# A change to a kernel

A Trainium2 kernel in raw Bass. Each change is traced through the code before it is run; then its result is given, and at the end why.

## The inputs

From the reference program:

~~~python
D_MODEL = 1024
BATCH = 1
SEQ = 512
DEPTH = 1
NSA_HEADS = 16
NSA_KV_GROUPS = 4
NSA_Q_PER_GROUP = NSA_HEADS // NSA_KV_GROUPS
NSA_HEAD_DIM = 64
CMP_BLOCK = 32
CMP_STRIDE = 16
CMP_HIDDEN = 4 * NSA_HEAD_DIM
SEL_BLOCK = 64
SEL_TOPK = 8
WINDOW = 512
Q_BLOCK = 64
SSM_D_INNER = 2 * D_MODEL
SSM_HEAD_DIM = 64
SSM_HEADS = SSM_D_INNER // SSM_HEAD_DIM
SSM_GROUPS = 4
SSM_STATE = 128
SSM_CONV = 4
SSM_CHUNK = 128
FFN_HIDDEN = 2816
FFN_CONV = 3
Q_W = NSA_HEADS * NSA_HEAD_DIM
KV_W = NSA_KV_GROUPS * NSA_HEAD_DIM
NSA_GATE_W = 3 * NSA_HEADS
SSM_BC_W = SSM_GROUPS * SSM_STATE
SSM_XBC_W = SSM_D_INNER + 2 * SSM_BC_W
IN_SIZES = (Q_W, KV_W, KV_W, KV_W, KV_W, KV_W, KV_W, NSA_GATE_W, SSM_D_INNER, SSM_XBC_W, SSM_HEADS, D_MODEL, D_MODEL)
IN_W = Q_W + 6 * KV_W + NSA_GATE_W + SSM_D_INNER + SSM_XBC_W + SSM_HEADS + 2 * D_MODEL
EPS = 1e-6
NEG_INF = -1e30
kernel_name = 'hybrid_nsa_ssd_convglu_block'
~~~

The reference program's inputs, by name, type and shape:

~~~text
x: float32 [1, 512, 1024]
norm1_w: float32 [1, 1024]
w_in: float32 [1, 1024, 9808]
nsa_q_gain: float32 [1, 64]
nsa_k_gain: float32 [1, 3, 64]
cmp_pe_k: float32 [1, 32, 64]
cmp_pe_v: float32 [1, 32, 64]
cmp_wk1: float32 [1, 2048, 256]
cmp_wk2: float32 [1, 256, 64]
cmp_wv1: float32 [1, 2048, 256]
cmp_wv2: float32 [1, 256, 64]
ssm_conv_w: float32 [1, 4, 3072]
ssm_conv_b: float32 [1, 3072]
ssm_dt_bias: float32 [1, 32]
ssm_a_log: float32 [1, 32]
ssm_d: float32 [1, 32]
ssm_norm_w: float32 [1, 2048]
w_proj_a: float32 [1, 1024, 1024]
w_proj_b: float32 [1, 2048, 1024]
w_out: float32 [1, 1024, 1024]
norm2_w: float32 [1, 1024]
ffn_w_up: float32 [1, 1024, 5632]
ffn_conv_w: float32 [1, 3, 5632]
ffn_conv_b: float32 [1, 5632]
ffn_w_down: float32 [1, 2816, 1024]
~~~

## The kernel

This version passes the check below. Parts that the changes do not touch are left out, as marked.

~~~python
from contextlib import ExitStack
import concourse.bass as bass
from concourse import mybir
F32 = mybir.dt.float32
F32R = mybir.dt.float32r
I32 = mybir.dt.int32
ALU = mybir.AluOpType
ACT = mybir.ActivationFunctionType
AX = mybir.AxisListType
ds = bass.ds
P = 128
T = 512
NT = T // P
D = 1024
KD = D // P
G = 4
R = 4
DH = 64
NH = G * R
NC = (T - 32) // 16 + 1
# ... lines 21 to 33 left out
CW, CB_, QG, KG = 0, 96, 120, 121
FW01, PEK, PEV = 0, 88, 104
FW2, FBI, N1, N2, SN = 0, 44, 88, 96, 104
PRE_BLOCKS = 13
GROUP_BLOCKS = 14
GATE_BLOCKS = 2 * KD
EARLY_GATES = 8
U_GRP = B_GRP = PRE_BLOCKS
U_GAT = B_GAT = PRE_BLOCKS + G * GROUP_BLOCKS
# ... lines 43 to 47 left out
OB, OC, OQ, OZ, OX = 0, 1, 2, 6, 10
# ... lines 49 to 54 left out
    before = [v for v in range(u) if slot_of(v) == slot_of(u)]
# ... lines 56 to 71 left out
        self.eng, self.sem, self.k = eng, sem, 0
# ... lines 73 to 77 left out
def program(nc, io, out, spill):
    with ExitStack() as ctx:
# ... lines 80 to 83 left out
        def sem(name):
            return ctx.enter_context(nc.semaphore(name))
# ... lines 86 to 96 left out
        pcol = sb("pcol", [P, 3, P])
# ... lines 98 to 170 left out
        zs = sb("zs", [P, NT, T], c=ph1)
        piece_a = sb("piece_a", [P, 2 * WID], c=ph1)
        piece_b = sb("piece_b", [P, 2 * WID], c=ph1)
        pT = [sb(f"pT_{n}", [P, WID], F32R, ph1) for n in ("hi", "lo")]
# ... lines 175 to 181 left out
        ystage = cols_e(2, 4).rearrange("p (b t) -> p b t", b=4)
# ... lines 183 to 197 left out
        yT = [sb("yT_hi", [P, 24, T], F32R, ph2), sb("yT_lo", [P, 24, T], F32R, ph2)]
# ... lines 199 to 216 left out
        tb = [bank("t0"), bank("t1")]
        s0, s1, s2, ob = bank("s0"), bank("s1"), bank("s2"), bank("ob")
        w_loaded = [sem("w_loaded0"), sem("w_loaded1")]
        w_hi, w_lo, mm_done, g_rel = sem("w_hi"), sem("w_lo"), sem("mm_done"), sem("g_rel")
        quad_rows = sem("quad_rows")
        x_loaded = [sem(f"x_loaded{i}") for i in range(NT)]
        n_loaded, pc_fill, pc_copied = sem("n_loaded"), sem("pc_fill"), sem("pc_copied")
        p_loaded, c_loaded, cst_ready, pe_added = (sem(n) for n in ("p_loaded", "c_loaded", "cst_ready", "pe_added"))
        const_ready, prow_zero = sem("const_ready"), sem("prow_zero")
        t_fill, t_rel = sem("t_fill"), sem("t_rel")
        act_seq, dve_seq, pool_seq = sem("act_seq"), sem("dve_seq"), sem("pool_seq")
        x_rstd, sumsq, xT_fill, h_hi, h_lo = (sem(n) for n in ("x_rstd", "sumsq", "xT_fill", "h_hi", "h_lo"))
        xn_ready = [sem(f"xn_ready{i}") for i in range(NT)]
        sp_in, sp_exp, sp_u, sp_ln, ea_log, adt_ready = (sem(n) for n in (
            "sp_in", "sp_exp", "sp_u", "sp_ln", "ea_log", "adt_ready"))
        hid_ready, kc_ready, gates_ready = (sem(n) for n in ("hid_ready", "kc_ready", "gates_ready"))
        r_hi, r_lo, kcs_hi = sem("r_hi"), sem("r_lo"), sem("kcs_hi")
        tokn_ready, gcopy_ready, vcg_ready = sem("tokn_ready"), sem("gcopy_ready"), sem("vcg_ready")
        v_hi, v_lo, pT_hi, pcT_hi = (sem(n) for n in ("v_hi", "v_lo", "pT_hi_done", "pcT_hi_done"))
        o_half, o_fold, hb_ready, cb_ready = sem("o_half"), sem("o_fold"), sem("hb_ready"), sem("cb_ready")
        c_fill, c_rel, tap_done, xd_ready = sem("c_fill"), sem("c_rel"), sem("tap_done"), sem("xd_ready")
# ... lines 238 to 244 stand in the diff
            "am_ready", "seg_fill", "seg_exp", "m_ready", "ymm"))
        am_lo, adt_split, qk_rooted, pcT_lo = sem("am_lo"), sem("adt_split"), sem("qk_rooted"), sem("pcT_lo")
        xdt_made, sq_summed = sem("xdt_made"), sem("sq_summed")
        xdt_ready, state_ready, yz_ready, ysq_done, yn_rstd, yn_ready = (sem(n) for n in (
            "xdt_ready", "state_ready", "yz_ready", "ysq_done", "yn_rstd", "yn_ready"))
        bar = [sem("phase1_over"), sem("phase2_over")]
        y_loaded = [sem(f"y_loaded{i}") for i in range(6)]
        yT_hi, yT_lo, xr_loaded = sem("yT_hi_done"), sem("yT_lo_done"), sem("xr_loaded")
        mrg_ready, m_hi, m_lo = sem("mrg_ready"), sem("m_hi"), sem("m_lo")
        x1T_fill, h2_hi, h2_lo, rrow_fill, rrow_ready = (sem(n) for n in (
            "x1T_fill", "h2_hi", "h2_lo", "rrow_fill", "rrow_ready"))
        x1_ready, x1_sumsq, x1_rstd, o_ready = (sem(n) for n in ("x1_ready", "x1_sumsq", "x1_rstd", "o_ready"))
# ... lines 257 to 271 stand in the diff
        x1T_banks = (s0, s1, s2, ob)
        xT_banks = (s0, s1, s2, ob, tb[1], gb[1], tb[0], s0)
        def gate_tile(s):
# ... lines 275 to 281 left out
        def x_unit(g, q):
            if q >= 4:
                return U_GRP + GROUP_BLOCKS * g + (OB, OC)[q - 4]
# ... lines 285 to 313 left out
        def _(sp):
            def load(u, parts):
                if u >= 2:
                    sp.wait_ge(w_lo, u - 1)
# ... lines 318 to 332 left out
            for slot in range(2):
                for r0, src, n in rows_of(slot):
                    sp.dma_start(prow[r0:r0 + n, slot, :], src).then_inc(p_loaded, 16)
            for half in range(2):
                cols = slice(DH * half, DH * (half + 1))
                sp.dma_start(prow[QG:QG + 1, 0, cols], io["nsa_q_gain"]).then_inc(p_loaded, 16)
                sp.dma_start(prow[KG:KG + 3, 0, cols], io["nsa_k_gain"][0]).then_inc(p_loaded, 16)
            for q, name in enumerate(("ssm_dt_bias", "ssm_a_log")):
                sp.dma_start(drow[:, q, :], io[name].broadcast_to((P, SH))).then_inc(p_loaded, 16)
            sp.dma_start(drow[:, 2, :], io["ssm_d"].broadcast_to((P, SH))).then_inc(c_loaded, 16)
            halves(2, w_in_cols(C_KC + P))
            halves(3, w_in_cols(C_KC + 2 * P))
            def compressor(tiles, names):
                for tile, name in zip(tiles, names):
                    sp.dma_start(tile[:, :, :], io[name][0].rearrange("(k p) n -> p k n", p=P)).then_inc(c_loaded, 16)
# ... lines 348 to 357 left out
            def heads_rows(u, g, q):
                rows = slice(2 * P * q, 2 * P * (q + 1))
                dst = wide(wraw[u % 2])
                qw = io["w_in"][0, rows, C_Q + 256 * g:C_Q + 256 * (g + 1)]
                kv = io["w_in"][0, rows, C_KS:C_KS + 4 * 256].rearrange("(k p) (s n) -> p k s n", p=P, s=4)
# ... lines 363 to 369 left out
            def gate_unit(s):
                halves(s + (U_GAT - EARLY_GATES), w_in_cols(s * P + C_GA))
# ... lines 372 to 375 left out
            x_in(7, 0, 0)
            qkv(8, 0, 2)
# ... lines 378 to 383 stand in the diff
                halves(u0 + OC, w_in_cols(g * P + C_C))
                for b in range(4):
                    if g < G - 1:
                        heads_rows(u0 + OQ + b, g + 1, b)
                    else:
# ... lines 389 to 394 stand in the diff
                    else:
                        halves(u0 + OX + q, w_in_cols((4 + q) * P + C_GA))
            for s in range(EARLY_GATES, EARLY_GATES + 5):
                gate_unit(s)
            def y_rows(i):
                sp.dma_start(yT[1][:, 4 * i:4 * i + 4, :].bitcast(F32),
                             spill[4 * i:4 * i + 4].rearrange("k p t -> p k t")).then_inc(y_loaded[i], 16)
            sp.wait_ge(bar[0], 2)
# ... lines 403 to 409 stand in the diff
                    y_rows(0)
                y_rows(s - EARLY_GATES - 4)
# ... lines 412 to 422 left out
            sp.wait_ge(bar[1], 2)
            sp.wait_ge(mm_done, U_OUT)
            for i in range(NT):
                sp.dma_start(xres[:, i, :], x_v[:, i, :]).then_inc(xr_loaded, 16)
# ... lines 427 to 434 left out
            def store(n):
                h, i = n // NT, n % NT
                sp.wait_ge(o_ready, n + 1)
                sp.dma_start(out_v[:, i, D // 2 * h:D // 2 * (h + 1)], otile[i][:, :]).then_inc(out_done[i], 16)
# ... lines 439 to 444 left out
            for half in range(2):
                sp.wait_ge(o_ready, 2 * NT + half)
# ... lines 447 to 449 left out
            for i in range(NT):
                sp.wait_ge(out_done[i], 48 if i == NT - 1 else 32)
# ... lines 452 to 510 left out
        def _(pe):
# ... lines 512 to 514 left out
            def transposes(tau, par, pieces):
                fill(tau)
                for dst, src in pieces:
                    n = src.shape[0]
                    last = nc.tensor.transpose(dst, src, ident[0:n, 0:n])
                last.then_inc(t_fill, 1)
            def ktile(par, slot, kk, movs, k, last):
                hi, lo = movs[0][:, k, :], movs[1][:, k, :]
# ... lines 523 to 611 left out
            def block_of(u, between=None):
                gemm(u, u % 2, [(u, 8)], hT, between)
# ... lines 614 to 671 left out
            for g in range(G):
# ... lines 673 to 675 left out
                u0 = U_GRP + GROUP_BLOCKS * g
                def comp_scores(tiles):
                    pe.wait_ge(gcopy_ready, g + 1)
                    pe.wait_ge(r_lo, g * 6 + 8)
                    tau, par = T_(K_CS)
                    if tiles[0]:
                        fill(tau)
                    for i in tiles:
                        for r in range(R):
                            o = (i % 2 * R + r) * 64
                            ins = nc.tensor.matmul((tb[par] if i >= 2 else ob)[:, o:o + 64], qs[r][:, P * i:P * (i + 1)],
                                                   kcg[:, :, :].rearrange("p a c -> p (a c)"), start=True, stop=True)
                    if tiles[0]:
                        ins.then_inc(t_fill, 1)
                    else:
                        ins.then_inc(c_fill, 1)
                def scores(n):
                    r, br = n // 2, n % 2
                    for q, (bk, tiles) in enumerate(((s0, (3,)), (s1, (2,)), (s2, (1, 0)))):
                        if n:
                            pe.wait_ge(s_rel, g * SG + (3 * (n - 1) + q + 1))
                        for i in tiles:
                            o = 256 if i == 0 else 0
                            w = P * (i + 1)
                            for k in (khh[br], kll[br]):
                                ins = nc.tensor.matmul(bk[:, o:o + w], qs[r][:, P * i:P * (i + 1)], k[:, 0:w],
                                                       start=k is khh[br], stop=k is kll[br])
                        ins.then_inc(s_fill, 1)
                def weighted_values(n):
# ... lines 705 to 710 left out
                    for j in range(NT):
                        pe.wait_ge(t_rel, tau_of(g, K_UNIT[n] + min(j, 2)) + 1)
# ... lines 713 to 717 left out
                    if br:
                        pe.wait_ge(vcg_ready, g + 1)
                        pe.wait_ge(t_rel, tau_of(g, K_CMP + 1) + 1)
# ... lines 721 to 723 left out
                def first_scores():
                    pe.wait_ge(r_lo, g * 6 + 5)
                    pe.wait_ge(pc_copied, 1)
# ... lines 727 to 742 stand in the diff
                        scores(n + 1)
                    def comp_transposes():
                        pe.wait_ge(pc_ready, g + 1)
                        for q in range(2):
                            tau, par = T_(K_CMP + q)
# ... lines 748 to 750 left out
                    def p_transposes(ms):
                        pe.wait_ge(p_ready, g * 8 + (n + 1))
                        for m in ms:
                            tau, par = T_(K_UNIT[n] + m)
                            transposes(tau, par, [(tb[par][:, offT[j] - offT[m] + P * (i - j):offT[j] - offT[m] + P * (i - j + 1)],
                                                   prob[n % 2][:, off[i] + P * j:off[i] + P * (j + 1)])
                                                  for j in PIECES[m] for i in range(j, NT)])
                    at = {0: (2, 5), 7: (5, 7)}.get(n, (3, 6))
# ... lines 759 to 766 stand in the diff
                    if n >= 4 or g < G - 1:
                        quad_window(u, n % 4, between)
                    else:
                        block_of(u, between)
                def xz_transposes(c):
                    pe.wait_ge(xc_ready, g * 2 + 1)
                    tau, par = T_(K_XZ + c)
                    transposes(tau, par, [(tb[par][:, P * b:P * (b + 1)], xcx[:, b, P * c:P * (c + 1)])
                                          for b in range(4)])
                block_of(u0 + OX, {2: lambda: weighted_values(7), 3: lambda: xz_transposes(0), 4: lambda: xz_transposes(1),
# ... lines 777 to 796 left out
                def states(c):
                    tau, par = T_(K_ST + c)
                    pe.wait_ge(t_rel, tau_of(g, K_BT + 1) + 1)
# ... lines 800 to 804 left out
                def step(k):
# ... lines 806 to 821 left out
                    if k % 2 == 1 and k < 7:
                        cc = c + 1
                        tau, par = T_(K_YO + c)
# ... lines 825 to 827 left out
                                         start=True, stop=True).then_inc(t_fill, 1)
                block_of(u0 + OX + 2, {0: lambda: step(0), 2: lambda: step(1), 4: lambda: step(2), 6: lambda: step(3)})
# ... lines 830 to 838 stand in the diff
                block_of(U_GAT + b)
            for m2 in range(KD // 2):
# ... lines 841 to 845 left out
            def wide_unit(u, rows, k0, banks, first, last, acc):
                pe.wait_ge(w_lo, u + 1)
                w, wl = wide(whi[slot_of(u)]), wide(wlo[slot_of(u)])
                for i in range(NT):
                    for kk in range(2):
                        hi, lo = (t[:, k0 + kk, P * i:P * (i + 1)] for t in rows)
                        start, stop = first and kk == 0, last and kk == 1
                        nc.tensor.matmul(banks[i][:, :], hi, w[:, kk, :], start=start, stop=False)
                        nc.tensor.matmul(banks[i][:, :], hi, wl[:, kk, :], start=False, stop=False)
# ... lines 855 to 908 left out
        def _(act):
            seq = Count(act, act_seq)
            def hi(u):
                v = last_in_slot(u)
                if v is not None:
                    if quad_rows_over(v):
                        act.wait_ge(quad_rows, quad_rows_over(v))
                    else:
                        act.wait_ge(mm_done, blocks_done(v))
                act.wait_ge(w_loaded[u % 2], loads_to(u))
                nc.scalar.activation(whi[slot_of(u)][:, :, :], wraw[u % 2][:, :, :], ACT.Copy).then_inc(w_hi, 1)
            def t_wait(tau):
                act.wait_ge(t_fill, tau + 1)
            def h_high(k):
                act.wait_ge(xT_fill, k + 1)
                nc.scalar.activation(hT[0][:, k, :], xT_banks[k][:, :], ACT.Copy,
                                     scale=pcol[:, 2, N1 + k:N1 + k + 1]).then_inc(h_hi, 1)
# ... lines 926 to 954 left out
            def stack_tokens(b):
# ... lines 956 to 958 left out
                for half in range(2):
# ... lines 960 to 962 left out
                    ins_ = nc.scalar.activation(cst[q][DH:P, gg, :], rows_[:, 1:T:2], ACT.Copy)
# ... lines 964 to 966 left out
            def evac_x(g, q, following=True):
                u = x_unit(g, q)
                act.wait_ge(mm_done, u + 1)
                if g:
                    act.wait_ge(conv_done, 6 * g)
                nc.scalar.activation(raw_tile(q), gb[u % 2][:, :], ACT.Copy).then_inc(g_rel, 1)
                if following:
                    hi(u + 3)
# ... lines 975 to 979 left out
            def evac_tokens(u, h, keys):
# ... lines 981 to 984 left out
                if keys:
                    ins_ = nc.scalar.activation(sq_k[:, :, 2 * h:2 * h + 2, :], src[:, :, :, 0:DH], ACT.Square)
                else:
                    ins_ = nc.scalar.activation(sq[:, :, 2 * h:2 * h + 2, :], src, ACT.Square)
                ins_.then_inc(g_rel, 1)
# ... lines 990 to 995 left out
            nc.scalar.activation(spt[0][:, :, :], tb[1][:, :].rearrange("p (i n) -> p i n", i=NT)[:, :, 48:80],
                                 ACT.Copy).then_inc(t_rel, 1)
# ... lines 998 to 1010 left out
            act.sem_inc(t_rel, 1)
            evac_x(0, 0)
            t_wait(3)
            nc.scalar.activation(hid[:, :, 0:NW], tb[1][:, :].rearrange("p (q n) -> p q n", q=4)[:, :, 0:NW],
                                 ACT.Copy).then_inc(t_rel, 1)
            t_wait(4)
            nc.scalar.activation(kv_c[:, :, :, :].rearrange("p q g d -> p (q g d)"), tb[0][0:NC, :], ACT.Copy).then_inc(t_rel, 1)
# ... lines 1018 to 1020 left out
            nc.scalar.activation(dec[:, :, :, :].rearrange("p q i h -> p (q i h)"), tb[1][:, 0:384], ACT.Exp).then_inc(t_rel, 1)
            evac_x(0, 1)
            evac_x(0, 2)
            t_wait(6)
            nc.scalar.activation(kcT[:, :, 0:NC], tb[0][:, 0:P].rearrange("p (g c) -> p g c", g=G)[:, :, 0:NC], ACT.Copy,
                                 scale=pcol[:, 0, KG:KG + 1]).then_inc(t_rel, 1)
            act.wait_ge(t_rel, TP)
            nc.scalar.activation(kcs[:, 0, :, :], kcT[:, :, :], ACT.Copy).then_inc(kcs_hi, 1)
# ... lines 1029 to 1035 stand in the diff
                                         scale=slopes[:, g * R + r:g * R + r + 1]).then_inc(cb_ready, 1)
            def spill_to(kt, src, stored):
                act.dma_start(spill[ds(kt, 1)].rearrange("a p t -> p (a t)"), src).then_inc(stored, 16)
            def y_square(g, c):
                act.wait_ge(yz_ready, g * 4 + (c + 1))
                if c:
                    act.wait_ge(ysq_done, g * 4 + c)
                nc.scalar.activation(junk[:, :], zs[:, c, :], ACT.Square, accum_out=stat[:, c:c + 1]).then_inc(ysq_done, 1)
            def y_scale(g):
# ... lines 1045 to 1060 stand in the diff
            def value_high(br):
                nc.scalar.activation(vst[:, br, :, 0, :], tokq[:, 2 + br, :, DH:P], ACT.Copy).then_inc(v_hi, 1)
            for g in range(G):
                u0 = U_GRP + GROUP_BLOCKS * g
                def T_(k):
                    tau = tau_of(g, k)
                    return tau, tau % 2
                ROUND_END = {0: (3,), 2: (4, 5), 3: (6,), 4: (7,), 6: (8, 9), 7: (10,)}
                def evac_gate(u, dst):
                    act.wait_ge(mm_done, u + 1)
                    nc.scalar.activation(dst, gb[u % 2][:, :], ACT.Copy).then_inc(g_rel, 1)
                    hi(u + 3)
                def evac_heads(i):
                    u = u0 + OQ + i
                    act.wait_ge(mm_done, u + 1)
                    src = gb[u % 2][:, :].rearrange("p (b n) -> p b n", b=4)
                    nc.scalar.activation(tokq[:, :, i, :], src, ACT.Copy)
                    nc.scalar.activation(sq[:, :, i, :], src[:, 0:2, :], ACT.Square)
                    nc.scalar.activation(sq_k[:, :, i, :], src[:, 2:4, 0:DH], ACT.Square).then_inc(g_rel, 1)
# ... lines 1080 to 1085 stand in the diff
                        evac_z(2 * (n // 2 - 2) + i)
                    elif g < G - 1:
                        if n == 1 and i == 0:
                            act.wait_ge(v_lo, g * 2 + 2)
                        evac_heads(2 * (n // 2) + i)
                def evac_block(n):
                    if n == 0:
                        act.wait_ge(v_lo, g * 2 + 2)
                    u = u0 + OQ + n
                    act.wait_ge(mm_done, u + 1)
                    nc.scalar.activation(gate_tile(n), gb[u % 2][:, :], ACT.Copy).then_inc(g_rel, 1)
                def evac_late(q):
                    if g < G - 1:
                        evac_x(g + 1, q)
                    else:
                        act.wait_ge(conv_done, G * 6)
                        evac_gate(u0 + OX + q, gate_tile(4 + q))
                def heads_high(e, g=g):
                    gain = HEADS[e][1]
                    tau = tau_of(g, K_BACK + e)
                    par = tau % 2
                    t_wait(tau)
                    if e in (1, 2):
                        nc.scalar.activation(khh[e - 1][:, :], tb[par][:, :], ACT.Copy,
                                             scale=pcol[:, 0, gain:gain + 1]).then_inc(r_hi, 1)
                    else:
                        r = 0 if e == 0 else 2
                        for rows in (slice(0, DH), slice(DH, P)):
                            nc.scalar.activation(qs[r + rows.start // DH][rows, :], tb[par][rows, :], ACT.Copy,
                                                 scale=pcol[rows, 0, gain:gain + 1]).then_inc(r_hi, 1)
# ... lines 1116 to 1132 left out
                def out_half(r):
# ... lines 1134 to 1137 left out
                    nc.scalar.activation(obuf[r // 2][to:to + DH, :], ob[fr:fr + DH, :], ACT.Copy).then_inc(o_half, 1)
                def o_out(pair):
                    act.wait_ge(o_fold, g * R + (2 * pair + 2))
                    spill_to(g * 2 + pair, obuf[pair][:, :], o_stored[pair])
                def exps(n, tiles=(3, 2, 1, 0)):
                    for i in tiles:
                        act.wait_ge(s_rel, g * SG + (3 * n + {3: 0, 2: 1, 1: 2, 0: 2}[i] + 1))
                        o, w = off[i], P * (i + 1)
                        nc.scalar.activation(prob[n % 2][:, o:o + w], sneg[n % 2][:, o:o + w], ACT.Exp, scale=-1.0,
                                             bias=negmx[n % 2][:, i:i + 1],
                                             accum_out=rsum[n % 2][:, i:i + 1]).then_inc(p_exp, 1)
                def am_low(k):
# ... lines 1150 to 1153 left out
                    for h in range(4):
                        e = g * SE + 4 * (k % 2) + h
                        ins_ = nc.scalar.activation(amask_lo[k % 2][:, h, :], tri_le[:, :], ACT.Copy,
                                                    scale=adtr[:, 1, k // 2, e:e + 1].bitcast(F32))
                    ins_.then_inc(am_lo, 1)
# ... lines 1159 to 1166 stand in the diff
                        act.wait_ge(conv_done, g * 6 + 4)
                        nc.scalar.activation(xcx[:, :, :], xcx[:, :, :], ACT.Silu).then_inc(xc_ready, 1)
                    if n in (2, 4, 6):
# ... lines 1170 to 1174 left out
                    for j in range(3):
                        tau, par = T_(K_UNIT[n] + j)
                        w = piece_w[j]
                        t_wait(tau)
                        if n > 0 and j == 0:
                            act.wait_ge(pv_done, g * 8 + n)
                        nc.scalar.activation(pT[0][:, offT[j]:offT[j] + w], tb[par][:, 0:w], ACT.Copy).then_inc(pT_hi, 1)
# ... lines 1182 to 1191 stand in the diff
                            act.wait_ge(c_sub, g + 1)
                            nc.scalar.activation(cs3, cs3, ACT.Exp).then_inc(c_exp, 1)
                    if n == 1:
                        for q in range(2):
                            tau, par = T_(K_CMP + q)
                            t_wait(tau)
                            for half in range(2):
                                rows = slice(DH * half, DH * (half + 1))
                                nc.scalar.activation(pcT[half][rows, 256 * q:256 * (q + 1)], tb[par][rows, 0:256],
                                                     ACT.Copy).then_inc(pcT_hi, 1)
                    if n == 0:
                        exps(1)
                    elif n < 7:
# ... lines 1205 to 1209 left out
                    elif n % 2:
                        evac_tile(n, 1)
                    for q in ROUND_END.get(n, ()):
                        hi(u0 + OQ + q)
                    if n == 2 and g < G - 1:
                        comp_bias(g + 1)
                act.wait_ge(g_rel, u0 + OX)
                nc.scalar.activation(zs[:, :, :], zs[:, :, :], ACT.Silu).then_inc(z_ready, 1)
# ... lines 1218 to 1222 left out
                for c in range(NT):
                    tau, par = T_(K_XZ + c)
                    t_wait(tau)
                    if c == 2:
                        t_wait(tau_of(g, K_XZ + 3))
                    nc.scalar.activation(xd[c], tb[par][:, :], ACT.Copy).then_inc(t_rel, 1)
# ... lines 1229 to 1231 left out
                act.wait_ge(t_rel, tau_of(g, K_BT))
                for q in range(2):
                    tau, par = T_(K_BT + q)
                    t_wait(tau)
                    nc.scalar.activation(Bt[:, 2 * q:2 * q + 2, :].rearrange("p c n -> p (c n)"), tb[par][:, 0:256],
                                         ACT.Copy).then_inc(t_rel, 1)
                def seg_e(k):
                    act.wait_ge(seg_fill, g * 8 + (k + 1))
                    if k >= 2:
                        act.wait_ge(ymm, g * 8 + (k - 1))
                    nc.scalar.activation(Ldec[k % 2][:, :, :].rearrange("p h n -> p (h n)"), (s1, s2)[k % 2][:, :],
# ... lines 1243 to 1249 stand in the diff
                    tau, par = T_(K_ST + c)
                    t_wait(tau)
                    dst = state[:, 0, :] if c == 0 else stc[:, c - 1, :]
                    nc.scalar.activation(dst, tb[par][:, :], ACT.Copy).then_inc(t_rel, 1)
# ... lines 1254 to 1267 left out
                        y_square(g, (k - 3) // 2)
                    if k == 5:
                        evac_late(2)
# ... lines 1271 to 1278 stand in the diff
            act.wait_ge(bar[0], 2)
            act.wait_ge(mm_done, U_GAT + 2)
            act.wait_ge(g_rel, B_GAT + 2)
            for s in range(EARLY_GATES + 2, GATE_BLOCKS):
                u = U_GAT - EARLY_GATES + s
                act.wait_ge(mm_done, u + 1)
                nc.scalar.activation(gate_tile(s), gb[u % 2][:, :], ACT.Sigmoid).then_inc(g_rel, 1)
                hi(u + 3)
                early = {2: chan[:, :, :], 4: sg[:, 0:2, :]}
                if s - EARLY_GATES in early:
                    part = early[s - EARLY_GATES]
                    nc.scalar.activation(part, part, ACT.Sigmoid).then_inc(gates_ready, 1)
# ... lines 1291 to 1298 stand in the diff
                    u = U_MRG + 3 * m
                    act.wait_ge(mm_done, u + 1)
                    act.wait_ge(mrg_ready, m * 2 + 2)
                    nc.scalar.activation(pj[:, 0, :], gb[B_MRG % 2][:, :], ACT.Copy).then_inc(g_rel, 1)
                    if m == 1:
                        nc.scalar.activation(xraw[:, :, :], xraw[:, :, :], ACT.Sigmoid).then_inc(gates_ready, 1)
                    hi(u + 3)
                    hi(u + 4)
                    act.wait_ge(mm_done, u + 3)
                    nc.scalar.activation(pj[:, 1, :], gb[(B_MRG + 1) % 2][:, :], ACT.Copy).then_inc(g_rel, 1)
                    hi(u + 5)
                    act.wait_ge(mrg_ready, m * 2 + 4)
                    nc.scalar.activation(mT[0][:, ds(m, 1), :].rearrange("p a t -> p (a t)"), hstage[j][:, :],
                                         ACT.Copy).then_inc(m_hi, 1)
# ... lines 1313 to 1322 left out
            def h2_high(k):
                act.wait_ge(x1T_fill, k + 1)
                nc.scalar.activation(h2T[0][:, k, :], x1T_banks[k % 4][:, :], ACT.Copy,
                                     scale=pcol[:, 2, N2 + k:N2 + k + 1]).then_inc(h2_hi, 1)
# ... lines 1327 to 1364 left out
        def _(dve):
            seq = Count(dve, dve_seq)
            V = nc.vector
            def rsqrt(dst, src, n, scale, last=None):
# ... lines 1369 to 1375 left out
                for it in range(3):
# ... lines 1377 to 1382 left out
                    ins_ = V.scalar_tensor_tensor(out_, a, 1.5, y, ALU.add, ALU.mult)
# ... lines 1384 to 1425 left out
            def conv(g, q):
# ... lines 1427 to 1430 left out
                for s in range(1, 4):
                    if s > 1:
                        seq.fence()
                    ins_ = V.scalar_tensor_tensor(y_[:, s:T], x_[:, 0:T - s], w[3 - s], y_[:, s:T], ALU.mult, ALU.add)
# ... lines 1435 to 1525 left out
            def value_consts(g):
                for r in range(R):
                    seq.done(V.tensor_copy(vcg[g % 2][32 * r:32 * r + NC, r, :, :], vc_all[:, g, :, :].bitcast(F32)))
                    low = 32 * ((r + 2) % R)
                    ins_ = V.tensor_copy(vcg[g % 2][low:low + NC, r, 0, :], vc_all[:, g, 0, :].bitcast(F32))
# ... lines 1531 to 1549 left out
            for g in range(G):
                u0 = U_GRP + GROUP_BLOCKS * g
                def T_(k):
                    return tau_of(g, k)
                def rel(k):
                    dve.wait_ge(t_rel, T_(k) + 1)
# ... lines 1556 to 1579 left out
                def ttr(n):
                    r = n // 2
                    dve.wait_ge(hb_ready, g * R + r + 1)
                    for q, (bk, tiles) in enumerate(((s0, (3,)), (s1, (2,)), (s2, (1, 0)))):
                        dve.wait_ge(s_fill, g * SG + (3 * n + q + 1))
                        for i in tiles:
                            o, w = 256 if i == 0 else 0, P * (i + 1)
                            ins_ = V.tensor_tensor_reduce(sneg[n % 2][:, off[i]:off[i] + w], bk[:, o:o + w],
# ... lines 1588 to 1596 left out
                for half in range(2):
                    if half:
                        dve.wait_ge(t_fill, T_(K_CS) + 1)
                    part = (ob, tb[T_(K_CS) % 2])[half][:, :].rearrange("p (n a c) -> p n a c", a=2, c=32)
                    rows = slice(8 * half, 8 * half + 8)
                    seq.done(V.tensor_tensor(cs3[:, rows, :], part[:, :, 0, 0:NC], cb3[:, rows, :], ALU.add))
                    seq.fence()
                    V.tensor_tensor(cs3[:, rows, :], part[:, :, 1, 0:NC], cs3[:, rows, :],
                                    ALU.add).then_inc((c_rel, t_rel)[half], 1)
                lo(u0 + 2)
                lo(u0 + 3)
                def comp_exponents():
# ... lines 1609 to 1612 left out
                    V.tensor_tensor(cs3, cs3, cstat[:, 0, :].unsqueeze(2).broadcast_to((P, NT * R, NC)),
                                    ALU.subtract).then_inc(c_sub, 1)
# ... lines 1615 to 1629 left out
                def scale(n):
# ... lines 1631 to 1636 left out
                    for i in range(NT):
                        pr = prob[n % 2][:, off[i]:off[i] + P * (i + 1)]
                        ins_ = V.tensor_scalar(pr, pr, pscale[n % 2][:, i:i + 1], None, ALU.mult)
# ... lines 1640 to 1649 stand in the diff
                                        pT[0][:, offT[j]:offT[j] + w].bitcast(F32), ALU.subtract).then_inc(t_rel, 1)
                def cmp_low():
                    for q in range(2):
                        dve.wait_ge(pcT_hi, g * 4 + (2 * q + 2))
                        cols = slice(256 * q, 256 * (q + 1))
                        for half in range(2):
                            rows, other = (slice(DH * h, DH * (h + 1)) for h in (half, 1 - half))
                            V.tensor_tensor(pcT[half][other, cols], tb[T_(K_CMP + q) % 2][rows, 0:256],
                                            pcT[half][rows, cols].bitcast(F32), ALU.subtract).then_inc(pcT_lo, 1)
                        dve.wait_ge(pcT_lo, g * 4 + (2 * q + 2))
                        dve.sem_inc(t_rel, 1)
# ... lines 1661 to 1668 left out
                for n in range(8):
                    scale(n)
                    if n in (1, 5):
                        lo(u0 + 4 + n)
# ... lines 1673 to 1685 left out
                    if n == 5 and g < G - 1:
                        dve.wait_ge(g_rel, u0 + OQ + 4)
# ... lines 1688 to 1765 left out
                lo(u0 + 14)
# ... lines 1767 to 1771 left out
            lo(U_GAT + 1)
            lo(U_GAT + 2)
            lo(U_GAT + 3)
            dve.drain().then_inc(bar[0], 1)
            dve.wait_ge(bar[0], 2)
            dve.wait_ge(mm_done, U_GAT + 2)
            dve.sem_inc(mrg_ready, 2)
            for s in range(EARLY_GATES + 2, GATE_BLOCKS):
                lo(U_GAT - EARLY_GATES + s + 2)
# ... lines 1781 to 1786 stand in the diff
            dve.wait_ge(yT_hi, 6)
            part = yT[1][:, 20:24, :]
            V.tensor_tensor(part, part.bitcast(F32), yT[0][:, 20:24, :].bitcast(F32), ALU.subtract).then_inc(yT_lo, 1)
            dve.wait_ge(gates_ready, 2)
            for m2 in range(KD // 2):
                if m2 == 2:
                    dve.wait_ge(gates_ready, 3)
                for j in range(2):
                    m = m2 * 2 + j
                    def one(t, k):
                        return t[:, ds(k, 1), :].rearrange("p a t -> p (a t)")
# ... lines 1798 to 1807 left out
                    V.tensor_tensor(one(mT[1], m), hstage[j][:, :], one(mT[0], m).bitcast(F32), ALU.subtract).then_inc(m_lo, 1)
# ... lines 1809 to 1812 left out
            def h2_rest(k):
                dve.wait_ge(h2_hi, k + 1)
                V.scalar_tensor_tensor(h2T[1][:, k, :], x1T_banks[k % 4][:, :], pcol[:, 2, N2 + k:N2 + k + 1],
                                       h2T[0][:, k, :].bitcast(F32), ALU.mult, ALU.subtract).then_inc(h2_lo, 1)
# ... lines 1817 to 1903 left out
def kernel(**inputs):
# ... lines 1905 to 1914 left out
    spill = nc.dram_tensor("spill", (24, P, T), F32, kind="Internal").ap()
# ... lines 1916 to 1918 left out
~~~

## The check

Each version is built for the chip and then run in the instruction-level simulator with its race detector on. The run must end, and the outputs must be finite and agree with the reference within bounds. A version can fail by a data race, a semaphore race, a deadlock, NaN or inf, wrong values, a read of memory that it has not written, or a refusal by the build. The simulator fills memory that was never written with NaN and refuses most reads of bytes that still belong to an earlier tile.

## Change 1, to the kernel above

~~~diff
--- before.py
+++ after.py
@@ -238,7 +238,7 @@
         s_fill, s_rel, c_sub, c_exp, pc_ready = (sem(n) for n in (
             "s_fill", "s_rel", "c_sub", "c_exp", "pc_ready"))
         p_exp, p_ready, pv_done = sem("p_exp"), sem("p_ready"), sem("pv_done")
-        y_ready, z_ready = sem("y_ready"), sem("z_ready")
+        y_ready, z_ready, y_turned = sem("y_ready"), sem("z_ready"), sem("y_turned")
         o_stored, z_stored = [sem("o_stored0"), sem("o_stored1")], sem("z_stored")
         conv_done, xc_ready = sem("conv_done"), sem("xc_ready")
         am_ready, seg_fill, seg_exp, m_ready, ymm = (sem(n) for n in (
@@ -257,15 +257,14 @@
         x1_acc, o_acc, out_done = sem("x1_acc"), sem("o_acc"), [sem(f"out_done{i}") for i in range(NT)]
         silu_u, u_conv, a_ready, a_hi, a_lo = (sem(n) for n in (
             "silu_u", "u_conv", "a_ready", "a_hi", "a_lo"))
-        TP, TG = 7, 47
+        TP, TG = 7, 43
         SG = 8 * 3 + 1
-        K_BACK, K_CS, K_Y, K_CMP, K_XZ, K_BT, K_ST, K_YO = 0, 4, 5, 15, 35, 39, 41, 44
-        K_UNIT = [9, 12, 17, 20, 23, 26, 29, 32]
+        K_BACK, K_CS, K_CMP, K_XZ, K_BT, K_ST, K_YO = 0, 4, 11, 31, 35, 37, 40
+        K_UNIT = [5, 8, 13, 16, 19, 22, 25, 28]
         PIECES = ((0,), (1,), (2, 3))
         def tau_of(g, k):
-            if g == 0:
-                return TP + k - (4 if k >= K_Y + 4 else 0)
-            return TP + g * TG - 4 + (k - K_Y if g == G else k)
+            return TP + g * TG + k
+        TURNS = {1: 2, 2: 3, 3: 0, 4: 1}
         HEADS = ((0, QG), (2, KG + 1), (3, KG + 2), (1, QG))
         CONVS = (0, 1, 2, 3, 4, 5)
         tok_banks = [(s0, s1, s2, ob), (gb[B_UP % 2], gb[(B_UP + 1) % 2], tb[0], tb[1])]
@@ -378,6 +377,12 @@
             qkv(9, 0, 3)
             for q in range(1, 4):
                 x_in(9 + q, 0, q)
+            def y_out(gy, n, c):
+                sp.wait_ge(y_turned, gy * 4 + n)
+                rows = spill[8 + 4 * gy:12 + 4 * gy].rearrange("k p t -> (k p) t").rearrange("(b i) t -> i b t", i=32)
+                for a in range(4):
+                    sp.dma_start(rows[:, :, P * c + 32 * a:P * c + 32 * (a + 1)],
+                                 ystage[32 * a:32 * (a + 1), c, :].rearrange("i (b t) -> i b t", t=32)).then_inc(z_stored, 16)
             for g in range(G):
                 u0 = U_GRP + GROUP_BLOCKS * g
                 halves(u0 + OB, w_in_cols(g * P + C_B))
@@ -389,6 +394,8 @@
                         halves(u0 + OQ + b, w_in_cols(b * P + C_GA))
                 for b in range(4):
                     z_rows(u0 + OZ + b, g, b)
+                    if g and b + 1 in TURNS:
+                        y_out(g - 1, b + 1, TURNS[b + 1])
                 for q in range(4):
                     if g < G - 1:
                         x_in(u0 + OX + q, g + 1, q)
@@ -403,7 +410,7 @@
             sp.wait_ge(mm_done, U_GAT + 2)
             for i in range(2):
                 sp.wait_ge(o_stored[i], 16 * (G + 1))
-            sp.wait_ge(z_stored, 64 * (G + 1))
+            sp.wait_ge(z_stored, 256 * (G - 1) + 128)
             for s in range(EARLY_GATES + 5, GATE_BLOCKS):
                 gate_unit(s)
                 if s == EARLY_GATES + 5:
@@ -727,16 +734,8 @@
                     if g:
                         pe.wait_ge(yz_ready, g * 4)
                     scores(0)
-                def y_transposes(gy, bs):
-                    pe.wait_ge(yn_ready, gy * 4 + 4)
-                    for b in bs:
-                        tau = tau_of(gy + 1, K_Y + b)
-                        transposes(tau, tau % 2, [(tb[tau % 2][:, P * c:P * (c + 1)], zs[:, c, P * b:P * (b + 1)])
-                                                  for c in range(NT)])
                 block_of(u0 + OB, {2: lambda: backs(2, g), 4: lambda: backs(3, g), 6: first_scores})
-                late_y = {6: lambda: y_transposes(g - 1, (0, 1)), 7: lambda: y_transposes(g - 1, (2,))} if g else {}
-                block_of(u0 + OC, {1: lambda: comp_scores((0, 1)), 3: lambda: comp_scores((2, 3)), 5: lambda: scores(1),
-                                   **late_y})
+                block_of(u0 + OC, {1: lambda: comp_scores((0, 1)), 3: lambda: comp_scores((2, 3)), 5: lambda: scores(1)})
                 for n in range(8):
                     r, br = n // 2, n % 2
                     if 0 < n < 7:
@@ -759,8 +758,6 @@
                     between = {at[0]: lambda: p_transposes((0, 1)), at[1]: lambda: p_transposes((2,))}
                     if n:
                         between[1] = lambda: weighted_values(n - 1)
-                    elif g:
-                        between[0] = lambda: y_transposes(g - 1, (3,))
                     if n == 1:
                         between[7] = comp_transposes
                     u = u0 + OQ + n
@@ -830,9 +827,15 @@
                 ahead = {3: lambda: backs(0, g + 1), 7: lambda: backs(1, g + 1)} if g < G - 1 else {}
                 block_of(u0 + OX + 3, {0: lambda: step(4), 2: lambda: step(5), 4: lambda: step(6), 6: lambda: step(7),
                                        **ahead})
-            block_of(U_GAT, {7: lambda: y_transposes(G - 1, (0,))})
-            block_of(U_GAT + 1, {0: lambda: y_transposes(G - 1, (1,)), 1: lambda: y_transposes(G - 1, (2,)),
-                                 2: lambda: y_transposes(G - 1, (3,))})
+            def y_transposes(bs):
+                pe.wait_ge(yn_ready, G * 4)
+                for b in bs:
+                    tau = tau_of(G, b)
+                    transposes(tau, tau % 2, [(tb[tau % 2][:, P * c:P * (c + 1)], zs[:, c, P * b:P * (b + 1)])
+                                              for c in range(NT)])
+            block_of(U_GAT, {7: lambda: y_transposes((0,))})
+            block_of(U_GAT + 1, {0: lambda: y_transposes((1,)), 1: lambda: y_transposes((2,)),
+                                 2: lambda: y_transposes((3,))})
             ya = [y[:, 0:8, :] for y in yT]
             yb_ = [y[:, 8:24, :] for y in yT]
             for b in range(2, GATE_BLOCKS - EARLY_GATES):
@@ -1029,7 +1032,6 @@
             act.wait_ge(t_fill, TP)
             act.sem_inc(o_stored[0], 16)
             act.sem_inc(o_stored[1], 16)
-            act.sem_inc(z_stored, 64)
             def comp_bias(g):
                 for r in range(R):
                     nc.scalar.activation(cbias[:, :, r, :], negdist_c[:, :, :], ACT.Copy,
@@ -1045,16 +1047,15 @@
                 act.wait_ge(yn_rstd, g + 1)
                 for c in range(2):
                     nc.scalar.activation(zs[:, c, :], zs[:, c, :], ACT.Copy, scale=rstd[:, c:c + 1]).then_inc(yn_ready, 1)
-            def y_back_out(g):
-                act.wait_ge(t_rel, tau_of(g + 1, K_Y))
+            def y_back_out():
                 for b in range(4):
-                    tau = tau_of(g + 1, K_Y + b)
+                    tau = tau_of(G, b)
                     t_wait(tau)
                     nc.scalar.activation(ystage[:, b, :], tb[tau % 2][:, :], ACT.Copy,
-                                         scale=pcol[:, 2, ds(g * 4 + (SN + b), 1)]).then_inc(y_ready, 1)
-                    act.wait_ge(y_ready, g * 4 + (b + 1))
+                                         scale=pcol[:, 2, ds((G - 1) * 4 + (SN + b), 1)]).then_inc(y_ready, 1)
+                    act.wait_ge(y_ready, b + 1)
                     act.sem_inc(t_rel, 1)
-                    spill_to(g * 4 + (8 + b), ystage[:, b, :], z_stored)
+                    spill_to((G - 1) * 4 + (8 + b), ystage[:, b, :], z_stored)
             def head_bias(g, r):
                 nc.scalar.activation(hbias[r % 2][:, :], negdist[:, :], ACT.Copy,
                                      scale=slopes[:, g * R + r:g * R + r + 1]).then_inc(hb_ready, 1)
@@ -1080,6 +1081,8 @@
                 def evac_z(c):
                     u = u0 + OZ + c
                     act.wait_ge(mm_done, u + 1)
+                    if g:
+                        act.wait_ge(y_turned, g * 4)
                     nc.scalar.activation(zs[:, c, :], gb[u % 2][:, :], ACT.Copy).then_inc(g_rel, 1)
                 def evac_tile(n, i):
                     if n >= 4:
@@ -1159,8 +1162,6 @@
                 exps(0)
                 if g:
                     y_scale(g - 1)
-                    y_back_out(g - 1)
-                    evac_x(g, 5, following=False)
                 cs3 = cs[:, :, :, :].rearrange("p i r c -> p (i r) c")[:, :, 0:NC]
                 for n in range(8):
                     if n == 7:
@@ -1182,10 +1183,7 @@
                         if 0 < n < 7 and j == 1:
                             exps(n + 1, (3, 2))
                         if n == 0 and j == 1:
-                            if g:
-                                hi(u0 + OQ + 2)
-                            else:
-                                evac_x(g, 5)
+                            evac_x(g, 5)
                         if n % 2 and j == (2 if n % 4 == 1 else 1):
                             evac_tile(n, 0)
                         if n == 0 and j == 2:
@@ -1243,7 +1241,8 @@
                                          ACT.Exp).then_inc(seg_exp, 1)
                 am_low(1)
                 seg_e(0)
-                act.wait_ge(z_stored, 64 * (g + 1))
+                if g:
+                    act.wait_ge(z_stored, 256 * g)
                 for c in range(3):
                     if c == 1:
                         seg_e(1)
@@ -1271,8 +1270,8 @@
             y_square(G - 1, 3)
             evac_late(3)
             y_scale(G - 1)
-            act.wait_ge(z_stored, 64 * G)
-            y_back_out(G - 1)
+            act.wait_ge(z_stored, 256 * (G - 1))
+            y_back_out()
             for b in range(2):
                 evac_gate(U_GAT + b, gate_tile(EARLY_GATES + b))
             act.drain().then_inc(bar[0], 1)
@@ -1291,8 +1290,14 @@
                 if s < EARLY_GATES + 8:
                     i = s - EARLY_GATES - 2
                     act.wait_ge(y_loaded[i], 16)
-                    nc.scalar.activation(yT[0][:, 4 * i:4 * i + 4, :], yT[1][:, 4 * i:4 * i + 4, :].bitcast(F32),
-                                         ACT.Copy).then_inc(yT_hi, 1)
+                    if 2 <= i < 5:
+                        for k in range(4 * i, 4 * i + 4):
+                            ins_ = nc.scalar.activation(yT[0][:, k, :], yT[1][:, k, :].bitcast(F32), ACT.Copy,
+                                                        scale=pcol[:, 2, SN - 8 + k:SN - 7 + k])
+                    else:
+                        ins_ = nc.scalar.activation(yT[0][:, 4 * i:4 * i + 4, :], yT[1][:, 4 * i:4 * i + 4, :].bitcast(F32),
+                                                    ACT.Copy)
+                    ins_.then_inc(yT_hi, 1)
             for m2 in range(KD // 2):
                 for j in range(2):
                     m = m2 * 2 + j
@@ -1640,10 +1645,15 @@
                         if i < NT - 1:
                             seq.done(ins_)
                     ins_.then_inc(p_ready, 1)
+                def y_turn(n):
+                    c = TURNS[n]
+                    if n == 1:
+                        dve.wait_ge(yn_ready, g * 4)
+                    V.transpose(ystage[:, c, :], zs[:, c, :]).then_inc(y_turned, 1)
                 def p_low(n, js=range(3)):
-                    if n == 0 and g:
-                        rel(K_UNIT[0] - 1)
                     for j in js:
+                        if g and n in TURNS and j == 2:
+                            y_turn(n)
                         dve.wait_ge(pT_hi, g * 24 + (3 * n + j + 1))
                         w = piece_w[j]
                         V.tensor_tensor(pT[1][:, offT[j]:offT[j] + w], tb[T_(K_UNIT[n] + j) % 2][:, 0:w],
@@ -1781,6 +1791,13 @@
                 if s > EARLY_GATES + 2:
                     i = s - EARLY_GATES - 3
                     dve.wait_ge(yT_hi, i + 1)
+                    if 2 <= i < 5:
+                        for k in range(4 * i, 4 * i + 4):
+                            ins_ = V.scalar_tensor_tensor(yT[1][:, k, :], yT[1][:, k, :].bitcast(F32),
+                                                          pcol[:, 2, SN - 8 + k:SN - 7 + k],
+                                                          yT[0][:, k, :].bitcast(F32), ALU.mult, ALU.subtract)
+                        ins_.then_inc(yT_lo, 1)
+                        continue
                     part = yT[1][:, 4 * i:4 * i + 4, :]
                     V.tensor_tensor(part, part.bitcast(F32), yT[0][:, 4 * i:4 * i + 4, :].bitcast(F32),
                                     ALU.subtract).then_inc(yT_lo, 1)
~~~

### Trace

1. The diff, in order.
 - Semaphores: `y_turned` is added.
 - Fill numbering: `TG` 47→43, new `K_*` and `K_UNIT`, a plain `tau_of`, and `TURNS`.
 - SP: `y_out` makes DMAs from `ystage` to `spill`, incrementing `z_stored`. It is called after `z_rows`. The wait before the late gates becomes `256 * (G - 1) + 128`.
 - PE: the y transposes of groups 0..2 leave, and those of group 3 stay.
 - ACT: the initial `act.sem_inc(z_stored, 64)` leaves. `y_back_out` serves the last group only, `evac_z` gains a `y_turned` wait, `evac_x(g, 5)` moves, and the `z_stored` waits are renumbered. The yT split scales tiles 8..19 by `pcol`.
 - DVE: `V.transpose` from `zs` to `ystage` in `p_low`, and a scaled low part for yT.

2. Fill numbering. Per group: 4 backs, 1 comp score, 24 unit pieces, 2 CMP, 4 XZ, 2 BT, 3 ST, 3 YO, which is 43. The indices are 0–3, 4, units 5–7 and 8–10, CMP 11–12, units 13–30, XZ 31–34, BT 35–36, ST 37–39, YO 40–42, with no gap. The tail uses `tau_of(G, b)` = 7 + 172 + b = 179..182, directly after 178. The old numbering gave 7 + 188 − 4 + (k − K_Y), which also starts where its group 3 ended at 190. The numbering closes.

3. Does `V.transpose(ystage[:, c, :], zs[:, c, :])` give what the DMA expects? The Trainium skill's VectorE page says the engine transposes independent 32×32 blocks. So `ystage[32a+i, c, 32b+t]` = `zs[32a+t, c, 32b+i]`: channel 32b+i, token 128c+32a+t. The DMA reads partitions 32a..32a+31 as `i (b t)`, and writes `rows[i, b, 128c+32a+t]` where row index is `(b i)` = 32b+i. That matches for a = 0 and for a = 3 (tokens 128c+96..127). Both operands are SBUF and F32, and start in partition 0. Layout closes.

4. Is the `SN` scale still applied once? `spill` row 8+4g+b formerly got `pcol[:, 2, SN + 4g + b]`. Groups 0..2 occupy tiles 8..19, which are i = 2, 3, 4, and the split uses `SN - 8 + k`: k = 8 gives SN, k = 19 gives SN+11. Group 3, tiles 20..23, is scaled in `y_back_out` by `(G - 1) * 4 + SN + b` = SN+12..SN+15, and i = 5 is copied unscaled. Low part: y·scale − hi, on the same raw `yT[1]`. Values close.

5. Can `evac_z` overwrite `zs` before it is turned? It waits `y_turned >= 4g`. For g = 1 that is 4, met by the turns at n = 1, 2, 3, 4 of group 1. `evac_tile` calls `evac_z` only for n ≥ 4, and its callers in the printed code run at odd n, so n = 5 is first, after the turn of n = 4 in `p_low(4)`. No cycle there. `y_out(g - 1, n, c)` waits `(g-1)*4 + n`: 1..4 for g = 1 and 9..12 for g = 3, matching the running count.

6. Does the first turn see final `zs`? `y_turn(1)` waits `yn_ready >= 4g`. For g = 1 that is the four scaled tiles of group 0. Later turns follow on the same DVE queue after that wait. The PE no longer reads `zs` in groups 1..3, so no PE reader is left to order.

7. Could `ystage` be overwritten while its DMAs read it? Each turn writes its own c. In group g ACT waits `z_stored >= 256 * g` before the state copies: g = 1 needs 256. One group issues four calls (b + 1 = 1..4, all in `TURNS`) of four DMAs at 16, which is 4 × 4 × 16 = 256. For g = 3, 768. This agrees. The wait before `y_back_out`, `256 * (G - 1)` = 768, agrees as well.

8. Does the last wait on `z_stored` agree with the increments? SP, after `bar[0]`: `sp.wait_ge(z_stored, 256 * (G - 1) + 128)` = 896. Producers in the new code: `y_out` is called for g = 1, 2, 3 only (`if g`), giving 3 × 256 = 768. `y_back_out` runs b = 0..3 with `spill_to(..., z_stored)` and `then_inc(stored, 16)`, giving 64. The seed `act.sem_inc(z_stored, 64)` is deleted. Sum: 768 + 64 = 832, 64 short.

9. Could a left-out line supply the missing 64? The old code tests this: seed 64 plus four `y_back_out` calls of 64 is 320, exactly the old final wait `64 * (G + 1)` = 320. The per-group wait `64 * (g + 1)` and the pre-tail wait `64 * G` also equal the printed increments at those points. So the old counts were fully explained by printed lines. The new per-group waits in step 7 are explained the same way, with no surplus. Each DMA raises its semaphore by its stated 16 in total, as the Trainium skill's DMA page states, however many engines it uses. The four narrow `a` slices therefore do not add extra counts beyond the 256.

10. What hangs on 832 against 896? SP stops before the loop `for s in range(EARLY_GATES + 5, GATE_BLOCKS)`, so `gate_unit(s)` for s = 13..15 and `y_rows` are never issued. ACT, at s = 10, waits `y_loaded[0] >= 16` and never gets it. DVE and PE then starve on `w_hi`, `w_lo` and `yT_hi`. No later instruction adds to `z_stored`, since ACT's stores all precede `bar[0]`. The wait is never met on any schedule.

11. Remaining place: `y_back_out` drops `act.wait_ge(t_rel, tau_of(g + 1, K_Y))` before its own `sem_inc(t_rel, 1)`. Could a YO release by another engine still be outstanding? `y_scale(G - 1)` waits `yn_rstd`, which comes after `y_square` of chunk 3 and so after `yz_ready` 16, which consumes the YO results. The exact releasing lines are left out, so only a weak doubt stays.

12. Weighing: layout, scale, numbering and the per-group handshakes all agree. The final SP wait asks for 896 where the printed increments end at 832, with certainty and on every schedule. The forecast is that the run stops with SP blocked there and the other engines waiting behind it.

Verdict before the run: it deadlocks (chance of passing: 4 in 100).

### Result

The version deadlocked.

~~~text
DeadlockException: Deadlock detected!
simulate(): machine quiescent with 21 timeline(s) still parked — deadlock:
  core 0 I-12020: parked on SemWait { wait: SyncWait { sync_type: semaphore, id: 102, ant_name: Some("w_hi"), wait_mode: sem_ge_imm, wait_value: Some(75), wait_reg: None }, receive_overhead_ns: 7 }
  core 0 I-12922: parked on SemWait { wait: SyncWait { sync_type: semaphore, id: 96, ant_name: Some("barrier_Pool_Activation_PE_DVE_SP_gather"), wait_mode: sem_ge_imm, wait_value: Some(4), wait_reg: None }, receive_overhead_ns: 8 }
  core 0 I-370: parked on SemWait { wait: SyncWait { sync_type: semaphore, id: 174, ant_name: Some("z_stored"), wait_mode: sem_ge_imm, wait_value: Some(896), wait_reg: None }, receive_overhead_ns: 0 }
[cut]
~~~

## Trying a fix

Steps 8 to 10 already found this. In the message, cut to three of 21 waits, I-370 is SP's `z_stored` wait for 896, where the increments end at 832; I-12020's `w_hi` 75 starves behind it. Only the new `+ 128` is wrong: the tail stores add 64.

~~~diff
--- before.py
+++ after.py
@@ -411,5 +411,5 @@
             for i in range(2):
                 sp.wait_ge(o_stored[i], 16 * (G + 1))
-            sp.wait_ge(z_stored, 256 * (G - 1) + 128)
+            sp.wait_ge(z_stored, 256 * (G - 1) + 64)
             for s in range(EARLY_GATES + 5, GATE_BLOCKS):
                 gate_unit(s)
~~~

The wait becomes 768 + 64 = 832, which is every increment that `y_out` and `y_back_out` make, so it is met and still covers every store before `y_rows` reads `spill`. The remaining risk lies in code the deadlock hid: the scaled split of tiles 8 to 19, whose `pcol` columns SN to SN+11 agree with the old ones, and the values written through the block transpose. Both recount correctly, so a pass is likely. Chance of passing: 87 in 100.

The patched version passed the check.

The pass confirms that 832 is reachable and that the scaled split and the block transposes, whose values the deadlock had kept from being compared, give outputs within the bounds; it tests no hunk alone, and the patched version was not run on a chip. The patch cures the fault: the wait equals the full sum of `z_stored`, so no store counted there escapes it. It gives up nothing of the change, and the other printed `z_stored` waits need no mending.

## Why change 1 failed

The rule, from the code's arithmetic: a wait above the sum of its semaphore's increments never ends. Before the change, `act.sem_inc(z_stored, 64)` made up the extra 64 that `64 * (G + 1)` asked for; the change deleted that seed but left 64 too many in the new final wait. A chip would hang too, since the semaphore has no further producer (not run).

The trace in hindsight. The forecast was right. Step 8 decided it, and step 9 rightly tied the old counts to the deleted seed; the message settles its doubt whether a left-out line adds the missing 64. Step 10's stop of SP is confirmed, but three details after it are false. ACT does not reach the wait for `y_loaded[0]`: at s = 10 it first calls `hi(u + 3)` for unit `U_GAT + 5` = 74, whose load is the unissued `gate_unit(13)`, so it stops on `w_loaded`. The parked wait for `w_hi` agrees, since `hi(74)` would have been the 75th increment. Nor does DVE get as far as its wait for `yT_hi`: at s = 11 it first calls `lo(74)`, which needs the high part that `hi(74)` never makes; nor PE as far as its `w_lo` wait for block 74, since `gemm` first waits for `g_rel` >= 73, which the stopped ACT never gives. Step 11's doubt about the dropped `t_rel` wait rested on left-out lines; the patched version leaves that code as it is and passed, which settles it for the simulator only.

To carry over. When a change alters a semaphore's increments or the counts that are waited for, add up the increments that can arrive before each wait must pass, and see that no wait asks for more, the final one included.
